# A change to a kernel

A Trainium2 kernel in raw Bass. Each change is traced through the code before it is run; then its result is given, and at the end why.

## The inputs

From the reference program:

~~~python
D_MODEL = 1024
BATCH = 1
SEQ = 512
DEPTH = 1
DEC_BATCH = 8
DEC_SEQ = 8
PAST_LEN = 2048
PAGE_SIZE = 128
N_HEADS = 8
HEAD_DIM = 128
HD_ATT = N_HEADS * HEAD_DIM
ATT_SCALE = HEAD_DIM ** -0.5
N_IDX_HEADS = 8
IDX_DIM = 64
IDX_SCALE = IDX_DIM ** -0.5 * N_IDX_HEADS ** -0.5
TOPK_MAX = 256
Q_BLOCK = 32
N_BUCKETS = 32
MAX_DISTANCE = 128
CHUNK = 128
SG_GROUPS = 8
SG_GROUP_DIM = 128
D_SG = SG_GROUPS * SG_GROUP_DIM
D_FF = 2816
CONV_W = 3
EPS = 1e-6
IN_SPLIT_SIZES = (HD_ATT, HD_ATT, HD_ATT, N_IDX_HEADS * IDX_DIM, N_IDX_HEADS, IDX_DIM, D_SG, D_SG, D_MODEL, D_MODEL)
W_IN_COLS = sum(IN_SPLIT_SIZES)
kernel_name = 'hybrid_dsa_gmlp_convffn_step'
_drawn_inputs = setup_inputs
def setup_inputs(seed: int = 0) -> dict:
    key = jax.random.key(seed)
    ks = jax.random.split(key, 24)
    f32 = jnp.float32
    n_pages = PAST_LEN // PAGE_SIZE
    n_used = DEC_BATCH * n_pages
    n_phys = n_used + n_used // 4
    def nrm(k, shape, scale=1.0):
        return jax.random.normal(k, shape, f32) * scale
    page_table = jax.random.permutation(ks[6], n_phys)[:n_used].reshape(DEC_BATCH, n_pages).astype(jnp.int32)
    return {
        'x_prompt': nrm(ks[0], (BATCH, SEQ, D_MODEL)),
        'x_sample': nrm(ks[1], (DEC_BATCH, DEC_SEQ, D_MODEL)),
        'cache_k': nrm(ks[2], (DEPTH, n_phys, PAGE_SIZE, N_HEADS, HEAD_DIM)),
        'cache_v': nrm(ks[3], (DEPTH, n_phys, PAGE_SIZE, N_HEADS, HEAD_DIM)),
        'cache_idx_k': nrm(ks[4], (DEPTH, n_phys, PAGE_SIZE, IDX_DIM)),
        'state_ffn_conv': nrm(ks[5], (DEPTH, DEC_BATCH, CONV_W - 1, 2 * D_FF)),
        'page_table': page_table,
        'rel_bias': nrm(ks[7], (N_BUCKETS, N_HEADS), 0.5),
        'norm_mix_g': 1.0 + nrm(ks[8], (DEPTH, D_MODEL), 0.05),
        'w_in': nrm(ks[9], (DEPTH, D_MODEL, W_IN_COLS), D_MODEL ** -0.5),
        'sg_norm_g': 1.0 + nrm(ks[10], (DEPTH, D_SG), 0.05),
        'sg_w_s': nrm(ks[11], (DEPTH, SG_GROUPS, CHUNK, CHUNK), CHUNK ** -0.5),
        'sg_b': 1.0 + nrm(ks[12], (DEPTH, SG_GROUPS, CHUNK), 0.05),
        'w_branch_a': nrm(ks[13], (DEPTH, HD_ATT, D_MODEL), HD_ATT ** -0.5),
        'w_branch_b': nrm(ks[14], (DEPTH, D_SG, D_MODEL), D_SG ** -0.5),
        'w_out': nrm(ks[15], (DEPTH, D_MODEL, D_MODEL), D_MODEL ** -0.5),
        'norm_ffn_g': 1.0 + nrm(ks[16], (DEPTH, D_MODEL), 0.05),
        'w_up': nrm(ks[17], (DEPTH, D_MODEL, 2 * D_FF), D_MODEL ** -0.5),
        'ffn_conv_w': nrm(ks[18], (DEPTH, CONV_W, 2 * D_FF), CONV_W ** -0.5),
        'ffn_conv_b': nrm(ks[19], (DEPTH, 2 * D_FF), 0.01),
        'w_down': nrm(ks[20], (DEPTH, D_FF, D_MODEL), D_FF ** -0.5),
        'norm_final_g': 1.0 + nrm(ks[21], (D_MODEL,), 0.05),
    }
def setup_inputs(seed=0):
    import zlib
    import numpy as np
    out = dict(_drawn_inputs(seed))
    spreads = {}
    factors = {'sg_b': 3.138, 'ffn_conv_b': 8.0}
    for name, (base, spread) in spreads.items():
        noise = np.random.default_rng([zlib.crc32(name.encode()), seed]).standard_normal(out[name].shape)
        drawn = base * np.exp(spread * noise) if base else spread * noise
        out[name] = jnp.asarray(drawn.astype(out[name].dtype))
    for name, factor in factors.items():
        out[name] = (out[name] * factor).astype(out[name].dtype)
    return out
~~~

## The kernel

This version passes the check below. Parts that the changes do not touch are left out, as marked.

~~~python
import math
from contextlib import ExitStack
import numpy as np
import concourse.bass as bass
from concourse import mybir
F32 = mybir.dt.float32
F32R = mybir.dt.float32r
I32 = mybir.dt.int32
ALU = mybir.AluOpType
ACT = mybir.ActivationFunctionType
AX_X = mybir.AxisListType.X
P = 128
D = 1024
KT = D // P
TP = 512
NB_, NS = 8, 8
TS = NB_ * NS
T = TP + TS
HALF = T // 2
R = 5
H, HD = 8, 128
IDX = 64
PAGE, NPAGES = 128, 16
PAST = PAGE * NPAGES
NKEY = PAST + NS
NPG = NPAGES + 1
NCOL = NPG * PAGE
FF = 2816
FB = FF // P
TOPK_P, TOPK_S = 128, 256
EPS = 1e-6
ATT_SCALE = HD ** -0.5
IDX_SCALE = IDX ** -0.5 * 8 ** -0.5
NEG = -float(2 ** 120)
MARK = -3.4028234663852886e38
ARENA = 16512
BIASW = 384
COL = dict(q=0, k=1024, v=2048, iq=3072, iw=3584, ik=3592, su=3656, sv=4680, ga=5704, gb=6728)
SP_OFF = [0, 128, 384, 768]
SP_COLS = 1280
_CONST = [('ident', 128), ('newcausal', 8), ('newblock', 64), ('caus', 128), ('bd', 64), ('rep', 64),
          ('swap', 128), ('dup', 128), ('selp', 512), ('selT', 256), ('hmask', 8), ('bucket', BIASW)]
KEPT = 6
# ... lines 44 to 47 left out
NCONST = _at
NKEPT = sum(w for _, w in _CONST[:KEPT])
def shape_constants():
    c = np.zeros((P, NCONST), np.float32)
    def put(name, a):
        o, w = COFF[name]
        a = np.asarray(a, np.float32).reshape(a.shape[0], -1)
        c[:a.shape[0], o:o + w] = a
# ... lines 56 to 73 left out
    put('newcausal', np.where(t[None, :] <= np.tile(t, NB_)[:, None], 0.0, NEG))
# ... lines 75 to 79 left out
    put('rep', (t[:, None] == np.tile(t, NB_)[None, :]).astype(np.float32))
# ... lines 81 to 87 left out
def hybrid_kernel(nc, x_prompt, x_sample, cache_k, cache_v, cache_idx_k, state_ffn_conv, page_table, rel_bias,
# ... lines 89 to 93 left out
    bias_scr = nc.dram_tensor("bias_scratch", (P, H, BIASW), F32, kind="Internal").ap()
    mask_scr = nc.dram_tensor("mask_scratch", (TS, NCOL), F32, kind="Internal").ap()
    sv_scr = nc.dram_tensor("sv_scratch", (R, P, D), F32, kind="Internal").ap()
    side_scr = {k: nc.dram_tensor(f"{k}_scratch", (P, KT, T), F32, kind="Internal").ap() for k in ('ga', 'gb', 'su')}
    x_scr = [nc.dram_tensor(f"x_scratch{i}", (P, KT, T), F32, kind="Internal").ap() for i in range(2)]
    class Singles:
        def __init__(self, banks):
            self.banks, self.fills, self.slots = banks, 0, {}
        def add(self, *name):
            self.slots[name] = (self.fills, self.fills % self.banks, self.fills // self.banks)
            self.fills += 1
    class Pairs:
        def __init__(self):
            self.uses, self.at, self.slots = [0, 0], 0, {}
        def add(self, *name, at=None):
            at = self.at if at is None else at
            self.slots[name] = (at, self.uses[at])
            self.uses[at] += 1
            self.at = 1 - at
# ... lines 113 to 115 left out
    SIDE_B = [(1, 1), (1, 1), (1, 1), (1, 1), (1, 2), (1, 2), (1, 2), (1, 2)]
    SIDE_K = [2, 5, 8, 11, 14]
    SIDE_V = [{8: 1}, {8: 1}, {8: 1}, {8: 1}, {8: 1}, {8: 1}, {8: 1}, {}]
    side_at, todo = {}, list(side)
    def put_side(place, n):
        side_at[place] = [todo.pop(0) for _ in range(n)]
# ... lines 122 to 125 left out
    for G in range(2):
        for kp in SIDE_K:
# ... lines 128 to 188 left out
    for G in range(2):
        for kp in range(NPG):
# ... lines 191 to 215 left out
    for kind in ('wb', 'out'):
# ... lines 217 to 234 left out
    NW, NH = 3, 2
    chunks, slot_value, chunk_list = {}, [0] * NW, []
    def add_chunk(name, loads, last_tile):
        n = len(chunk_list)
        slot_value[n % NW] += 16 * loads
        chunks[name] = (n, slot_value[n % NW])
        chunk_list.append((name, last_tile))
# ... lines 242 to 255 left out
    DOWN = [(0, 0), (1, 0), (0, 1), (1, 1)] + [(c, kh) for c in range(2, 8) for kh in range(2)]
# ... lines 257 to 259 left out
    with ctx:
        def at(name, off, words, dt=F32, rows=P):
            return nc.alloc_sbuf_tensor_at(name, [rows, words], dt, offset=ARENA + 4 * off)
        def blocks(a, n):
            return a.rearrange("p (n c) -> p n c", n=n)
        BLK = KT * T
# ... lines 266 to 280 left out
        ST = at("ST", o_st, 120)
        VT = at("VT", o_vt, 200)
        ones = at("ones", o_ones, P)
        PTAB = at("PTAB", o_ptab, NB_ * NPAGES, I32, 1)
        CST = at("CST", o_cst, NCONST)
        NBr = blocks(at("NBr", o_nbr, 272)[:, :], 2)
        W = [at(f"W{i}", o_w + 2048 * i, 2048) for i in range(NW)]
        WL = [at(f"WL{i}", o_w + 2048 * i, 2048, F32R) for i in range(NW)]
        WH = [at(f"WH{i}", o_wh + 2048 * i, 2048, F32R) for i in range(NH)]
        R1 = at("R1", o_r1, 9728)
        R2 = at("R2", o_r2, 4608)
        SR = at("SR", o_sr, NCOL)
        R3 = at("R3", o_r3, 7424)
        RB = at("RB", o_rb, 2048)
        IKWT = blocks(at("IKWT", o_ikw, 360)[:, :], 5)
        IWS = blocks(at("IWS", o_ikw + 360, 40)[:, :], 5)
        class Act:
            def __init__(self, name, hi, lo, n=KT):
                self.whole = blocks(at(name, lo, n * T)[:, :], n)
                self.hi = blocks(at(name + "_hi", hi, n * T, F32R)[:, :], n)
                self.lo = blocks(at(name + "_lo", lo, n * T, F32R)[:, :], n)
            def hi_block(self, k):
                return self.hi[:, k, :]
            def lo_block(self, k):
                return self.lo[:, k, :]
            def whole_block(self, k):
                return self.whole[:, k, :]
# ... lines 308 to 312 left out
        GAT = blocks(at("GAT", o_xl, BLK)[:, :], KT)
        GBT = blocks(at("GBT", o_xh, BLK)[:, :], KT)
# ... lines 315 to 317 left out
        SQ = [blocks(at(f"SQ{i}", o, BLK)[:, :], KT) for i, o in enumerate((o_xh, o_r1, o_x))]
        YN = SQ[2]
        xT = [xT0, xT1, xT2]
        oaT, obT, mT = oa.whole, ob.whole, mg.whole
        NG = 18
        GA = [[at(f"G{i}{s}", o, 2 * T * n, d) for i, (o, n) in enumerate(((o_r1, NG), (o_xh, FB - NG)))]
              for s, d in (("", F32), ("_hilo", F32R))]
        o_conv = o_r1 + 2 * T * NG
        CV = at("CV", o_conv, 4752)
        RSF = at("RSF", o_conv + 4752, T)
        STH = at("STH", o_tmp, 1496)
        STG = at("STG", o_tmp, 2 * T)
        stage = [STG[:, T * i:T * i + T] for i in range(2)]
        def gated(f, part):
            g, i = (0, f) if f < NG else (1, f - NG)
            return GA[1][g][:, 2 * T * i + T * part:2 * T * i + T * part + T]
        def gated_whole(f):
            g, i = (0, f) if f < NG else (1, f - NG)
            return GA[0][g][:, 2 * T * i + T:2 * T * i + 2 * T]
        def const(name, rows=P):
            o, w = COFF[name]
            return CST[0:rows, o:o + w]
        ident = const('ident')
        XL = blocks(R1[:, 0:5120], 5)
        BV = blocks(R1[:, 5120:8192], H)
        RBB = blocks(R1[0:32, 8192:9216], H)
        VR = blocks(R1[:, 9216:9472], 2)
        RBT = R1[0:32, 9472:9480]
        iqT = blocks(R2[:, 0:2304], 4)
        IKW = R2[:, 2304:2880]
        IKPAD = blocks(R2[:, 2880:3904], 2)
        MS = R3[:, 0:SP_COLS]
        IQB = blocks(R3[:, 1280:1792], 4)
        IQSW = blocks(R3[:, 1792:2048], 4)
        IKN = [R3[:, 2048 + 512 * i:2560 + 512 * i].rearrange("p (j a d) -> p j a d", j=4, a=2) for i in range(4)]
        IKT = [R3[:, 4096 + 512 * i:4608 + 512 * i] for i in range(2)]
        RL = [R3[:, 5120 + 512 * i:5632 + 512 * i] for i in range(2)]
        RL2 = [R3[:, 6144 + 512 * i:6656 + 512 * i] for i in range(2)]
        SWM = blocks(R3[:, 7168:7424], 4)
        IKNEW = blocks(ST[:, 0:32], 4)
        RLN = ST[:, 32:64]
        TMP32 = blocks(ST[:, 64:96], 4)
        IWC = ST[:, 96:100]
# ... lines 361 to 363 left out
        RS = [SR[:, 0:T], RSF[:, :], RSF[:, :]]
        S = SR[0:TS, :]
        BT = blocks(RB[:, 0:2048], H)
        qT = blocks(R2[:, :], H)
        V = blocks(R1[:, 0:4096], 4)
        kT = blocks(R1[:, 4096:8704], H)
        Vn = R1[:, 8704:9728]
        MB = R3[:, 1280:2560]
        L = [R3[:, 2560 + 1280 * i:3840 + 1280 * i] for i in range(2)]
        PT = blocks(R3[:, 5120:7168], 4)
        KO = [R3[:, 5120 + 1024 * i:6144 + 1024 * i] for i in range(2)]
        ring = [R1[:, 1024 * i:1024 * i + 1024] for i in range(8)]
        LS = blocks(R2[:, 0:2 * NCOL], 2)
        OS = [blocks(R2[:, 256 * i:256 * i + 256], 2) for i in range(2)]
        MG = SR
        QN = blocks(R1[:, 8192:8704], H)
        NBd = [R2[:, 4352:4608], at("NBd1", o_ikw, 256)[:, :]]
        PTs = R3[:, 0:2 * NCOL].rearrange("p (g k c) -> p g k c", g=2, k=NPG)
        QB = R3[:, 4352:6400].rearrange("p (g h j c) -> p g h j c", g=2, h=H, j=4)
        kTn = blocks(R3[:, 6400:7424], H)
        KR = [blocks(R1[:, 4096 * i:4096 * i + 4096], 4) for i in range(2)]
        KTB = [a.rearrange("p (n k r) -> p n k r", n=16, r=4) for a in (RB[:, 0:2048], R3[:, 0:2048], R3[:, 2048:4096])]
        SV = blocks(R1[:, 4608:9728], 5)
        SG = R3[:, 0:1024]
        SB = blocks(R3[:, 1024:2048], 8)
        WS = blocks(R3[:, 2048:3072], 8)
        WT = blocks(R3[:, 3072:4096], 8)
        BD = blocks(R3[0:TS, 4096:4608], 8)
        TMPS = [SR[:, 576 * i:576 * i + 576] for i in range(2)]
        JUNK = SR[:, 1152:2176]
        HPb = [[CV[:, 594 * (2 * i + k):594 * (2 * i + k) + 594] for k in range(2)] for i in range(2)]
        CB = [[CV[:, 2376 + 592 * (2 * i + k):2968 + 592 * (2 * i + k)] for k in range(2)] for i in range(2)]
        SRAW = blocks(R1[:, 5760:6528], 6)
        STT_ = STH[:, 0:704]
        HCP = STH[:, 704:792]
        HCS = STH[:, 792:1496]
        CO = blocks(RB[:, 0:896], 7)
        YO = blocks(R1[:, 0:1024 * R], R)
        MX = [ST[:, 24 + 16 * i:28 + 16 * i] for i in range(2)]
        NM = [ST[:, 28 + 16 * i:32 + 16 * i] for i in range(2)]
        SU = [ST[:, 32 + 16 * i:36 + 16 * i] for i in range(2)]
        RC = [ST[:, 36 + 16 * i:40 + 16 * i] for i in range(2)]
        SS = ST[:, 60:65]
        EARLY = ST[:, 112:114]
        PS = ctx.enter_context(nc.psum_tensor("PS", [P, 8, 512], F32))
        sems = {}
        def S_(name):
            if name not in sems:
                sems[name] = ctx.enter_context(nc.semaphore(name))
            return sems[name]
        single_filled = S_("single_filled")
        pair_filled = [S_(f"pair_filled{i}") for i in range(2)]
        single_drained = [S_(f"single_drained{i}") for i in range(4)]
        pair_drained = [S_(f"pair_drained{i}") for i in range(2)]
        weights_in = [S_(f"weights_in{i}") for i in range(NW)]
        idx_in = [[S_(f"idx_pages_in{a}_{i}") for i in range(4)] for a in range(2)]
        page_in = [S_(f"page_in{i}") for i in range(8)]
        block = ctx.enter_context(nc.Block())
        def bank(*n):
            return PS[:, 4 + single.slots[n][1], :]
        def pbank(*n):
            return PS[:, 2 * pair.slots[n][0]:2 * pair.slots[n][0] + 2, :]
        def ptile(*n):
            return pbank(*n)[:, :, 0:HALF]
        def halves(a):
            return a.rearrange("p (a t) -> p a t", a=2)
        def filled(e, *n):
            if n in single.slots:
                e.wait_ge(single_filled, single.slots[n][0] + 1)
            else:
                at, use = pair.slots[n]
                e.wait_ge(pair_filled[at], use + 1)
        def drained(e, *n):
            if n in single.slots:
                e.wait_ge(single_drained[single.slots[n][1]], single.slots[n][2] + 1)
            else:
                at, use = pair.slots[n]
                e.wait_ge(pair_drained[at], use + 1)
        def claim(e, *n):
            if n in single.slots:
                _, k, use = single.slots[n]
                if use:
                    e.wait_ge(single_drained[k], use)
            else:
                k, use = pair.slots[n]
                if use:
                    e.wait_ge(pair_drained[k], use)
        def drains(*n):
            return single_drained[single.slots[n][1]] if n in single.slots else pair_drained[pair.slots[n][0]]
        def width(r):
            return P if r < 4 else TS
        def chunk_used(e, n):
            name, last_tile = chunk_list[n]
            if name[0] == 'dn' and name[2] == 0:
                e.wait_ge(S_("down_halves"), name[1] + 1)
            else:
                filled(e, *last_tile)
        def page_freed(e, seq):
            if seq < 8:
                if seq == 0:
                    filled(e, 'pv', H - 1)
                    e.wait_ge(S_("v_stored"), 32)
                if seq == 4:
                    e.wait_ge(S_("ring_free"), 1)
                return
            G, kind, n = seq // 128, seq // 64 % 2, seq % 64
            if kind == 0 and n >= 8:
                e.wait_ge(S_("k_transposed"), 32 * G + 2 * (n // 4 - 1))
            elif kind == 0:
                e.wait_ge(S_("v_pages_used"), 64 * G - 4 + 4 * (n // 4))
            elif n < 8:
                e.wait_ge(S_("k_transposed"), 32 * G + 30 + 2 * (n // 4))
            else:
                e.wait_ge(S_("v_pages_used"), 64 * G + n - 7)
        def next_chunk(tile):
            n = chunk_of(tile)
            return chunk_list[n + NW][0] if chunk_list[n][1] == tile else None
        def chunk_of(tile):
            return chunks[(tile[0], tile[1])][0] if tile[0] == 'sv' else chunks[(tile[0], tile[1] // 2)][0]
        def chunk_words(name):
            return {'ikw': 72 * KT, 'dn': 11 * P}.get(name[0], 256 * KT)
        POOL_SPLITS = ('k', 'v', 'sv')
        low_count, counts = {}, [0, 0]
        for name, _ in chunk_list:
# ... lines 488 to 490 left out
        def split_low(e, *name):
            n, c = chunks[name][0], chunk_words(name)
            e.wait_ge(S_("high_ready"), n + 1)
            e.tensor_tensor(WL[n % NW][:, 0:c], W[n % NW][:, 0:c], WH[n % NH][:, 0:c].bitcast(F32),
                            ALU.subtract).then_inc(low_count[name][0], 1)
        def down_splits(c):
            return (4 + c,) if c < 2 else (2 * c + 2, 2 * c + 3) if c < 7 else ()
        def split_after(split):
            first, seen = {}, set()
# ... lines 500 to 512 left out
            def after(*tile):
                for n in first.get(tile, ()):
                    if n + 1 < len(chunk_list):
                        split(*chunk_list[n + 1][0])
            return after
        def page_id(e, b, kp):
            return e.value_load(PTAB[0:1, b * NPAGES + kp:b * NPAGES + kp + 1], min_val=0, max_val=n_phys - 1)
        def idx_pages(e, s, a):
            kc, p = s // 4, s % 4
            for j in range(4):
                v = page_id(e, 2 * p + a, 4 * kc + j)
                e.dma_start(IKN[s % 4][:, j, a, :], cache_idx_k[0, bass.ds(v, 1), :, :].rearrange("o p d -> (o p) d"))\
                    .then_inc(idx_in[a][s % 4], 16)
        @block.sync
        def _(sp):
            w_in_v = w_in[0].rearrange("(k p) n -> p k n", p=P)
            def load_chunk(name):
                n = chunks[name][0]
                slot = n % NW
                if n >= NW:
# ... lines 533 to 583 left out
            for k in ('k', 'v', 'sv'):
                for i in range(4):
                    if (k, i) != ('k', 0) and (k, i) != ('sv', 3):
                        load_chunk((k, i))
            def side_loads(*place):
                for tile in side_at.get(place, ()):
                    name = next_chunk(tile)
                    if name:
                        load_chunk(name)
            for h in range(H):
                for i in range(2):
                    side_loads('B', h, i)
            def load_page(seq):
                if seq >= 256:
                    return
                G, kind, n = seq // 128, seq // 64 % 2, seq % 64
                page_freed(sp, seq)
                if kind == 0:
                    bb, kp = n % 4, n // 4
                    v = page_id(sp, 4 * G + bb, kp)
                    sp.dma_start(KR[kp % 2][32 * bb:32 * bb + 32, :, :],
                                 cache_k[0, bass.ds(v, 1)].rearrange("o (k r) h d -> k (o r) (h d)", r=4))\
                        .then_inc(page_in[seq % 8], 16)
                else:
                    v = page_id(sp, 4 * G + n // 16, n % 16)
                    sp.dma_start(ring[seq % 8], cache_v[0, bass.ds(v, 1)].rearrange("o p h d -> (o p) (h d)"))\
                        .then_inc(page_in[seq % 8], 16)
            def load_quad(seq):
                for i in ((0, 2, 1, 3) if seq // 64 % 2 == 0 else range(4)):
                    load_page(seq + i)
            load_quad(0)
            load_quad(4)
            side_loads('start')
            for G in range(2):
                for kp in range(NPAGES):
                    load_quad(128 * G + 4 * kp + 8)
                    if kp:
                        side_loads('K', G, kp - 1)
                side_loads('K', G, NPAGES - 1)
                side_loads('softmax', G, 0)
                side_loads('softmax', G, 1)
                for b in range(4):
                    for kp in range(NPG):
                        if kp < NPAGES:
                            load_page(128 * G + 64 + 16 * b + kp + 8)
                        side_loads('V', G, b, kp)
            side_loads('end')
            filled(sp, *side[-1])
            for i in range(2):
                sp.wait_ge(S_(f"side_stored{i}"), 16 * len(side) // 2)
            for i in range(4):
# ... lines 635 to 638 left out
            sp.dma_start(SV[0:TS, 4, :], sv_scr[4, 0:TS, :]).then_inc(S_("sv_back"), 16)
            sp.dma_start(SG, bass.AP(sg_norm_g.tensor, 0, [[0, P], [1, 1024]])).then_inc(S_("sg_in"), 16)
            sp.dma_start(SB, bass.AP(sg_b.tensor, 0, [[0, P], [1, 1024]]).rearrange("p (g t) -> p g t", g=8))\
                .then_inc(S_("sg_in"), 16)
            sp.dma_start(WS, sg_w_s[0].rearrange("g t s -> t g s")).then_inc(S_("ws_in"), 16)
# ... lines 644 to 689 left out
        def _(pool):
            steps = [0]
            def link(ins):
                steps[0] += 1
                ins.then_inc(S_("pool_step"), 1)
                pool.wait_ge(S_("pool_step"), steps[0])
# ... lines 696 to 710 left out
            pool.wait_ge(S_("bias_out"), 16)
            pool.dma_start(BT, bass.AP(bias_scr.tensor, 127, [[H * BIASW - 1, P], [BIASW, H], [1, 256]]))\
                .then_inc(S_("bt_in"), 16)
            for g in range(2):
                for j in range(4):
                    for b in range(4):
                        pool.dma_start(NBr[32 * j + 8 * b:32 * j + 8 * b + 8, g, :],
                                       bass.AP(bias_scr.tensor, 127 + (4 * g + j) * BIASW,
                                               [[H * BIASW - 1, 8], [1, 136]])).then_inc(S_("nbr_in"), 16)
            drained(pool, 'ikw')
# ... lines 721 to 746 left out
            def bias_mask(h):
                if h:
                    drained(pool, 'pl', h - 1, 3)
                pool.tensor_tensor(MB[:, 0:128], MS[:, 0:128], BT[:, h, 128:256], ALU.add)
                for r in range(1, 4):
                    o = SP_OFF[r] + P * (r - 1)
                    if r > 1:
                        pool.tensor_scalar(MB[:, SP_OFF[r]:o], MS[:, SP_OFF[r]:o], BT[:, h, 0:1], None, ALU.add)
                    last = pool.tensor_tensor(MB[:, o:o + 256], MS[:, o:o + 256], BT[:, h, :], ALU.add)
                last.then_inc(S_("bias_mask_ready"), 1)
# ... lines 757 to 765 left out
            for h in range(1, H):
                bias_mask(h)
                if h % 2 and h < 7:
                    split_low(pool, 'sv', (h + 1) // 2)
            filled(pool, 'pv', H - 1)
            drained(pool, 'pv', H - 1)
            pool.wait_ge(S_("k_stored0"), 48)
            pool.wait_ge(S_("k_stored1"), 32)
            pool.memset(QB, 0.0).then_inc(S_("queries_cleared"), 1)
            link(pool.memset(kTn[:, :, TS:P], 0.0))
            link(pool.tensor_copy(kTn[:, :, 0:TS], kT[:, :, TP:T]))
            link(pool.tensor_copy(QN, qT[:, :, TP:T]))
            pool.memset(ST[0:1, 110:111], 0.0).then_inc(S_("ring_free"), 1)
            pool.wait_ge(S_("sample_mask"), 1)
            pool.dma_start(mask_scr, S).then_inc(S_("mask_out"), 16)
            pool.wait_ge(S_("mask_out"), 16)
            for j in range(4):
                pool.dma_start(MG[32 * j:32 * j + 32, :], mask_scr[0:32, :]).then_inc(S_("mask_in0"), 16)
            pool.wait_ge(S_("sample_queries"), 1)
            pool.wait_ge(S_("nbr_in"), 16 * 32)
            pool.wait_ge(S_("stored_pool"), 32)
            for g in range(2):
                pool.tensor_scalar(NBd[g][:, 0:128], NBr[:, g, 0:128], NBr[:, g, 0:1], None, ALU.subtract)
                pool.tensor_scalar(NBd[g][:, 128:192].rearrange("p (b t) -> p b t", b=8),
                                   NBr[:, g, None, 128:136].broadcast_to([P, 8, 8]), NBr[:, g, 0:1], None,
                                   ALU.subtract)
                pool.memset(NBd[g][:, 192:256], 0.0).then_inc(S_("new_bias"), 1)
            drained(pool, 'kl', 0, NPG - 1)
            for j in range(4):
                pool.dma_start(MG[32 * j:32 * j + 32, :], mask_scr[32:64, :]).then_inc(S_("mask_in1"), 16)
            pool.wait_ge(S_("ws_in"), 16)
            pool.affine_select(out=WS, in_=WS, pattern=[[0, 8], [-1, P]], compare_op=ALU.is_ge, fill=0.0,
                               base=0, channel_multiplier=1).then_inc(S_("ws_causal"), 1)
            pool.wait_ge(S_("sv_normed"), 1)
            pool.dma_start(sgv_sample[0].rearrange("b s d -> (b s) d"), SV[0:TS, 4, :]).then_inc(S_("stored_pool"), 16)
            pool.wait_ge(S_("su_back"), 16)
            for g in range(8):
# ... lines 803 to 808 left out
            def squares_sum(i):
                for k in range(1, 7):
                    pool.wait_ge(S_("squares_act"), (0, 4, 12)[i] + k + 1)
                    pool.tensor_tensor(SQ[i][:, 0, :], SQ[i][:, 0, :], SQ[i][:, k, :], ALU.add)\
                        .then_inc(S_("squares_summed"), 1)
                    pool.wait_ge(S_("squares_summed"), 6 * i - 6 + k)
# ... lines 815 to 842 left out
        def _(pe):
            def done(ins, *n):
                ins.then_inc(single_filled if n in single.slots else pair_filled[pair.slots[n][0]], 1)
            def split(name, width, nk=KT):
                n = chunks[name][0]
                pe.wait_ge(*low_count[name])
                return (blocks(WH[n % NH][:, 0:nk * width], nk), blocks(WL[n % NW][:, 0:nk * width], nk))
            def products(out, wts, cols, x, k, n, tokens, first, last):
                hi, lo = wts
                pe.matmul(out, hi[:, k, cols], x.hi_block(n)[:, tokens], start=first, stop=False)
                pe.matmul(out, hi[:, k, cols], x.lo_block(n)[:, tokens], start=False, stop=False)
                return pe.matmul(out, lo[:, k, cols], x.hi_block(n)[:, tokens], start=False, stop=last)
            def project3(name, wts, cols, x, ready=None):
                claim(pe, *name)
                m = cols.stop - cols.start
                for a in range(2):
                    for k in range(KT):
                        if ready and a == 0:
                            ready(k)
                        last = products(ptile(*name)[0:m, a, :], wts, cols, x, k, k,
                                        slice(HALF * a, HALF * a + HALF), k == 0, k == KT - 1)
                done(last, *name)
            def column(c):
                return slice(P * (c % 2), P * (c % 2) + P)
            def rms_sum(i, k):
                if i and k == 0:
                    pe.wait_ge(S_("squares_summed"), 6 * i)
                elif i or k < 4:
# ... lines 871 to 880 left out
            def row_tile(kind, c, r):
                hi, lo = split((kind, c), 256)
                claim(pe, kind, c, r)
                out, t = pbank(kind, c, r)[0:width(r), 0, 0:256], slice(P * r, P * r + width(r))
                for k in range(KT):
                    pe.matmul(out, xn1.hi_block(k)[:, t], hi[:, k, :], start=(k == 0), stop=False)
                    pe.matmul(out, xn1.hi_block(k)[:, t], lo[:, k, :], start=False, stop=False)
                    last = pe.matmul(out, xn1.lo_block(k)[:, t], hi[:, k, :], start=False, stop=(k == KT - 1))
                done(last, kind, c, r)
            def column_tile(kind, c):
                project3((kind, c), split((kind, c // 2), 256), column(c), xn1)
            def sides(*place):
                for tile in side_at.get(place, ()):
                    (row_tile if tile[0] == 'sv' else column_tile)(*tile)
# ... lines 895 to 999 left out
            def prompt_logits(h):
                for r in range(4):
                    claim(pe, 'pl', h, r)
                    done(pe.matmul(bank('pl', h, r)[:, 0:P * (r + 1)], qT[:, h, P * r:P * r + P],
                                   kT[:, h, 0:P * (r + 1)], start=True, stop=True), 'pl', h, r)
# ... lines 1005 to 1032 left out
            for G in range(2):
                for kp in range(NPAGES):
                    if (G, kp) == (0, 0):
                        pe.wait_ge(S_("sample_queries"), 1)
# ... lines 1037 to 1068 left out
                drained(pe, 'st', G, 1, 4)
                for b in range(4):
                    claim(pe, 'o', G, b)
                    for kp in range(NPG):
                        if kp < NPAGES:
                            seq = 128 * G + 64 + 16 * b + kp
                            pe.wait_ge(page_in[seq % 8], 16 * (seq // 8 + 1))
                            page = ring[seq % 8]
                        else:
                            page = Vn[:, :]
                        for u in range(2):
                            for j in range(4):
                                h = 4 * u + j
                                last = pe.matmul(bank('o', G, b)[32 * j:32 * j + 32, HD * u:HD * u + HD],
                                                 PTs[:, u, kp, 32 * j:32 * j + 32], page[:, HD * h:HD * h + HD],
                                                 start=(kp == 0 and u == 0), stop=(kp == NPG - 1),
                                                 skip_group_check=True)
                        if kp < NPAGES:
                            last.then_inc(S_("v_pages_used"), 1)
                        else:
# ... lines 1089 to 1140 left out
            def down(c, kh):
# ... lines 1142 to 1144 left out
                for a in range(2):
                    out, t = ptile('dn', c)[:, a, :], slice(HALF * a, HALF * a + HALF)
                    for k in range(11):
                        n = 11 * kh + k
                        if c == 0 and a == 0:
                            pe.wait_ge(S_("act_ready"), n + 1)
                        pe.matmul(out, hi[:, k, :], gated(n, 0)[:, t], start=(n == 0), stop=False)
# ... lines 1152 to 1180 left out
        def _(act):
            def split_high(*name):
                n, value = chunks[name]
                act.wait_ge(weights_in[n % NW], value)
                if n >= NH:
                    chunk_used(act, n - NH)
                c = chunk_words(name)
                act.activation(WH[n % NH][:, 0:c], W[n % NW][:, 0:c], ACT.Copy).then_inc(S_("high_ready"), 1)
            def square(i, kind, c):
                if kind:
                    drained(act, kind, c)
                act.activation(SQ[i][:, c, :], xT[i][:, c, :], ACT.Square).then_inc(S_("squares_act"), 1)
            def root(i):
                drained(act, 'rms', i, 0)
                drained(act, 'rms', i, 1)
                act.activation(RS[i], RS[i], ACT.Sqrt).then_inc(S_("rms_root"), 1)
            def high(x, k, ready, value, signal):
                act.wait_ge(S_(ready), value)
                act.activation(x.hi_block(k), x.whole_block(k), ACT.Copy).then_inc(S_(signal), 1)
# ... lines 1200 to 1217 left out
            def sides(*place):
                for tile in side_at.get(place, ()):
                    side_tile(*tile)
            def query(c):
                after('q', c)
                filled(act, 'q', c)
                act.activation(halves(qT[:, c, :]), ptile('q', c), ACT.Copy, scale=ATT_SCALE).then_inc(drains('q', c), 1)
# ... lines 1225 to 1254 left out
            for s in range(18):
# ... lines 1256 to 1260 left out
                if 1 <= s < 17:
# ... lines 1262 to 1268 left out
                    act.activation(RL2[(s - 1) % 2], bank('s1', s - 1), ACT.Relu).then_inc(drains('s1', s - 1), 1)
                if s % 2 == 1 and s < 16:
                    query(s // 2)
            filled(act, 's1n')
# ... lines 1273 to 1278 left out
            for r in range(R):
                for q in range(2):
                    filled(act, 'kt', r, q)
                    if r >= 2 and q == 0:
                        act.wait_ge(S_(f"k_stored{r % 2}"), 16 * (r // 2))
                    act.activation(KO[r % 2][0:width(r), 512 * q:512 * q + 512], bank('kt', r, q)[0:width(r)],
                                   ACT.Copy).then_inc(drains('kt', r, q), 1)
            def prompt_exp(h):
                act.wait_ge(S_("max_ready"), h + 1)
                for r in range(4):
                    n, o = P * (r + 1), SP_OFF[r]
                    last = act.activation(L[h % 2][:, o:o + n], L[h % 2][:, o:o + n], ACT.Exp,
                                          bias=NM[h % 2][:, r:r + 1], accum_out=SU[h % 2][:, r:r + 1])
                last.then_inc(S_("exp_done"), 1)
# ... lines 1293 to 1322 left out
            for G in range(2):
                for bb in range(4):
                    for j in range(4):
                        t = TP + 32 * G + 8 * bb
                        last = act.activation(QB[32 * bb:32 * bb + 32, G, :, j, 8 * bb:8 * bb + 8],
                                              qT[32 * j:32 * j + 32, :, t:t + 8], ACT.Copy)
            last.then_inc(S_("sample_queries"), 1)
            sides('start')
            for G in range(2):
                for kp in range(NPAGES):
                    sides('K', G, kp)
                act.wait_ge(S_("sample_max"), G + 1)
                for g in range(2):
                    act.activation(LS[:, g, :], LS[:, g, :], ACT.Exp, bias=NM[0][:, g:g + 1],
                                   accum_out=SU[0][:, g:g + 1]).then_inc(S_("sample_exp"), 1)
# ... lines 1338 to 1380 left out
            def gated_high(f):
                act.wait_ge(S_("act_whole"), f + 1)
                act.activation(gated(f, 0), gated_whole(f), ACT.Copy).then_inc(S_("act_high"), 1)
            for f in range(FB):
                for k in range(2):
# ... lines 1386 to 1393 left out
                    act.activation(hp[:, 514:594].rearrange("p (b c) -> p b c", b=8)[:, :, 2:10],
                                   pt[:, 1, TP - HALF:HALF].rearrange("p (b c) -> p b c", b=8), ACT.Copy)\
                        .then_inc(drains('up', f, k), 1)
                    if k == 1 and f:
                        gated_high(f - 1)
                    drained(act, 'up', f, k)
# ... lines 1400 to 1419 left out
        def _(dve):
            steps = [0]
            def link(ins):
                steps[0] += 1
                ins.then_inc(S_("dve_step"), 1)
                dve.wait_ge(S_("dve_step"), steps[0])
            def low(x, k, ready, value, signal):
                dve.wait_ge(S_(ready), value)
                dve.tensor_tensor(x.lo_block(k), x.whole_block(k), x.hi_block(k).bitcast(F32), ALU.subtract)\
                    .then_inc(S_(signal), 1)
            after = split_after(lambda *name: split_low(dve, *name) if name[0] not in POOL_SPLITS else None)
            def squares_low():
                for k in range(4, 8):
                    dve.tensor_tensor(SQ[0][:, k, :], xT0[:, k, :], xT0[:, k, :], ALU.mult)\
                        .then_inc(S_("squares_dve"), 1)
# ... lines 1435 to 1441 left out
                def whole(k):
                    dst = YN if i == 2 else (xn1, xn2)[i].whole
                    dve.scalar_tensor_tensor(dst[:, k, :], xT[i][:, k, :], VT[:, gcol + k:gcol + k + 1], RS[i],
                                             ALU.mult, ALU.mult).then_inc(S_("xn_whole"), 1)
# ... lines 1446 to 1493 left out
            def prompt_best(r):
                n, o = P * (r + 1), SP_OFF[r]
                for k in range(TOPK_P // 8):
                    link(dve.max(MAX8P, MS[:, o:o + n]))
                    link(dve.match_replace(MS[:, o:o + n], MAX8P, MS[:, o:o + n], MARK))
                dve.tensor_scalar(MS[:, o:o + n], MS[:, o:o + n], MARK, NEG, ALU.not_equal, ALU.mult)\
                    .then_inc(S_("prompt_mask"), 1)
# ... lines 1501 to 1530 left out
            def sample_best(n):
                for _ in range(min(n, rounds[0])):
                    rounds[0] -= 1
                    link(dve.max(MAX8, S[:, 0:NKEY]))
                    link(dve.match_replace(S[:, 0:NKEY], MAX8, S[:, 0:NKEY], MARK))
            sample_best(18)
            def prompt_max(h):
                dve.wait_ge(S_("bias_mask_ready"), h + 1)
                for r in range(4):
                    n, o = P * (r + 1), SP_OFF[r]
                    filled(dve, 'pl', h, r)
                    dve.tensor_tensor_reduce(out=L[h % 2][:, o:o + n], in0=bank('pl', h, r)[:, 0:n], in1=MB[:, o:o + n],
                                             scale=1.0, scalar=MARK, op0=ALU.add, op1=ALU.max,
                                             accum_out=MX[h % 2][:, r:r + 1]).then_inc(drains('pl', h, r), 1)
                drained(dve, 'pl', h, 3)
                dve.tensor_scalar(NM[h % 2], MX[h % 2], -1.0, None, ALU.mult).then_inc(S_("max_ready"), 1)
# ... lines 1547 to 1565 left out
            dve.tensor_tensor(S[:, PAST:PAST + TS].rearrange("p (b t) -> p b t", b=8),
                              const('newblock', TS).rearrange("p (b t) -> p b t", b=8),
                              M8[:, None, :].broadcast_to([TS, 8, 8]), ALU.add).then_inc(S_("sample_mask"), 1)
            def splits(*place):
                for tile in side_at.get(place, ()):
                    after(*tile)
            splits('start')
            for G in range(2):
                def logits(kp):
                    filled(dve, 'kl', G, kp)
                    if kp == 0:
                        dve.wait_ge(S_(f"mask_in{G}"), 64)
                    for g in range(2):
                        last = dve.scalar_tensor_tensor(LS[:, g, P * kp:P * kp + P],
                                                        bank('kl', G, kp)[:, P * g:P * g + P],
                                                        NBr[:, g, 0:1], MG[:, P * kp:P * kp + P], ALU.add, ALU.add)
                    last.then_inc(drains('kl', G, kp), 1)
                def transposed(kp):
                    for bb in range(4):
                        seq = 128 * G + 4 * kp + bb
                        dve.wait_ge(page_in[seq % 8], 16 * (seq // 8 + 1))
                    for u in range(2):
                        n = 2 * kp + u
                        if n in (1, 2):
                            if G == 0:
                                filled(dve, 'pv', H - 1)
                            else:
                                filled(dve, 'o', 0, 3)
                        if n >= 3:
                            if n % 2 == 0:
                                filled(dve, 'kl', G, (n - 3) // 2)
                            else:
                                dve.wait_ge(S_("k_half_used"), 16 * G + (n - 3) // 2 + 1)
                        elif G and n == 0:
                            filled(dve, 'kl', 0, NPAGES - 1)
                        dve.transpose(KTB[n % 3].rearrange("p n k r -> p r n k"), KR[kp % 2][:, :, 512 * u:512 * u + 512]
                                      .rearrange("p r (n d) -> p r n d", n=16))\
                            .then_inc(S_("k_transposed"), 1)
                for kp in range(NPAGES):
                    transposed(kp)
                    if kp >= 2:
# ... lines 1607 to 1631 left out
                for b in range(4):
                    for kp in range(NPAGES):
                        splits('V', G, b, kp)
                    filled(dve, 'o', G, b)
# ... lines 1636 to 1640 left out
                    last.then_inc(drains('o', G, b), 1)
                    splits('V', G, b, NPAGES)
            for k in range(8):
                low(oa, k, "oa_high", k + 1, "oa_split")
# ... lines 1645 to 1704 left out
            def residual(kind, x, back, c):
                filled(dve, kind, c)
                dve.wait_ge(S_(back), 16)
                dve.tensor_tensor(halves(x[:, c, :]), halves(x[:, c, :]), ptile(kind, c), ALU.add)\
                    .then_inc(drains(kind, c), 1)
# ... lines 1710 to 1719 left out
            def gated_low(f):
                dve.wait_ge(S_("act_high"), f + 1)
                dve.tensor_tensor(gated(f, 1), gated_whole(f), gated(f, 0).bitcast(F32), ALU.subtract)\
                    .then_inc(S_("act_ready"), 1)
# ... lines 1724 to 1763 left out
def window(c):
    return bass.AP(c.tensor, c.offset + 514, [c.ap[0], [10, 8], [1, 8]])
_INS = ['x_prompt', 'x_sample', 'cache_k', 'cache_v', 'cache_idx_k', 'state_ffn_conv', 'page_table', 'rel_bias',
        'norm_mix_g', 'w_in', 'sg_norm_g', 'sg_w_s', 'sg_b', 'w_branch_a', 'w_branch_b', 'w_out', 'norm_ffn_g',
        'w_up', 'ffn_conv_w', 'ffn_conv_b', 'w_down', 'norm_final_g']
_OUTS = [(1, TP, D), (NB_, NS, D), (1, 1, TP, H, HD), (1, 1, TP, H, HD), (1, 1, TP, IDX), (1, 1, 2, 2 * FF),
         (1, NB_, NS, H, HD), (1, NB_, NS, H, HD), (1, NB_, NS, IDX), (1, NB_, 2, 2 * FF), (1, NB_, NS, D)]
def kernel(**inputs):
# ... lines 1772 to 1775 left out
    for name in _INS:
        a = np.ascontiguousarray(inputs[name])
        arrays[f"in_{name}"] = a
        args.append(nc.dram_tensor(f"in_{name}", a.shape, mybir.dt.from_np(a.dtype), kind="ExternalInput").ap())
    c = shape_constants()
    arrays["in_consts"] = c
    args.append(nc.dram_tensor("in_consts", c.shape, F32, kind="ExternalInput").ap())
    for i, shape in enumerate(_OUTS):
        args.append(nc.dram_tensor(f"out_{i}", shape, F32, kind="ExternalOutput").ap())
# ... lines 1785 to 1788 left out
~~~

## The check

Each version is built for the chip and then run in the instruction-level simulator with its race detector on. The run must end, and the outputs must be finite and agree with the reference within bounds. A version can fail by a data race, a semaphore race, a deadlock, NaN or inf, wrong values, a read of memory that it has not written, or a refusal by the build. The simulator fills memory that was never written with NaN and refuses most reads of bytes that still belong to an earlier tile. The race detector takes semaphore waits and drains, with what follows from them, as order. Queue order serves between TensorE's matmuls and transposes, except in the row-tile case below; on another engine it does not order a compute instruction's write after an earlier compute instruction's read, whatever the distance. It also counts as data races, when nothing orders them, two engines on one PSUM bank and 32-partition quadrant, reads included; two matmuls from different row tiles of one tiling mode into one bank and quadrant; and two Pool instructions in which different Q7 cores both read or both write the same 16 partitions, the cores being counted from each operand's start partition. A wait on an engine's compute instruction covers its earlier compute instructions. Most reads of SBUF or PSUM bytes last written under another tensor's name are refused, padding included.

## Change 1, to the kernel above

~~~diff
--- before.py
+++ after.py
@@ -523,6 +523,21 @@
                 v = page_id(e, 2 * p + a, 4 * kc + j)
                 e.dma_start(IKN[s % 4][:, j, a, :], cache_idx_k[0, bass.ds(v, 1), :, :].rearrange("o p d -> (o p) d"))\
                     .then_inc(idx_in[a][s % 4], 16)
+        def load_page(e, seq):
+            if seq >= 256:
+                return
+            G, kind, n = seq // 128, seq // 64 % 2, seq % 64
+            page_freed(e, seq)
+            if kind == 0:
+                bb, kp = n % 4, n // 4
+                v = page_id(e, 4 * G + bb, kp)
+                e.dma_start(KR[kp % 2][32 * bb:32 * bb + 32, :, :],
+                            cache_k[0, bass.ds(v, 1)].rearrange("o (k r) h d -> k (o r) (h d)", r=4))\
+                    .then_inc(page_in[seq % 8], 16)
+            else:
+                v = page_id(e, 4 * G + n // 16, n % 16)
+                e.dma_start(ring[seq % 8], cache_v[0, bass.ds(v, 1)].rearrange("o p h d -> (o p) (h d)"))\
+                    .then_inc(page_in[seq % 8], 16)
         @block.sync
         def _(sp):
             w_in_v = w_in[0].rearrange("(k p) n -> p k n", p=P)
@@ -593,24 +608,9 @@
             for h in range(H):
                 for i in range(2):
                     side_loads('B', h, i)
-            def load_page(seq):
-                if seq >= 256:
-                    return
-                G, kind, n = seq // 128, seq // 64 % 2, seq % 64
-                page_freed(sp, seq)
-                if kind == 0:
-                    bb, kp = n % 4, n // 4
-                    v = page_id(sp, 4 * G + bb, kp)
-                    sp.dma_start(KR[kp % 2][32 * bb:32 * bb + 32, :, :],
-                                 cache_k[0, bass.ds(v, 1)].rearrange("o (k r) h d -> k (o r) (h d)", r=4))\
-                        .then_inc(page_in[seq % 8], 16)
-                else:
-                    v = page_id(sp, 4 * G + n // 16, n % 16)
-                    sp.dma_start(ring[seq % 8], cache_v[0, bass.ds(v, 1)].rearrange("o p h d -> (o p) (h d)"))\
-                        .then_inc(page_in[seq % 8], 16)
             def load_quad(seq):
-                for i in ((0, 2, 1, 3) if seq // 64 % 2 == 0 else range(4)):
-                    load_page(seq + i)
+                for i in range(2 if seq // 64 % 2 == 0 else 4):
+                    load_page(sp, seq + i)
             load_quad(0)
             load_quad(4)
             side_loads('start')
@@ -625,7 +625,9 @@
                 for b in range(4):
                     for kp in range(NPG):
                         if kp < NPAGES:
-                            load_page(128 * G + 64 + 16 * b + kp + 8)
+                            seq = 128 * G + 64 + 16 * b + kp + 8
+                            if seq // 64 % 2 or seq % 4 < 2:
+                                load_page(sp, seq)
                         side_loads('V', G, b, kp)
             side_loads('end')
             filled(sp, *side[-1])
@@ -772,15 +774,14 @@
             pool.wait_ge(S_("k_stored0"), 48)
             pool.wait_ge(S_("k_stored1"), 32)
             pool.memset(QB, 0.0).then_inc(S_("queries_cleared"), 1)
+            load_page(pool, 2)
+            load_page(pool, 3)
             link(pool.memset(kTn[:, :, TS:P], 0.0))
             link(pool.tensor_copy(kTn[:, :, 0:TS], kT[:, :, TP:T]))
             link(pool.tensor_copy(QN, qT[:, :, TP:T]))
             pool.memset(ST[0:1, 110:111], 0.0).then_inc(S_("ring_free"), 1)
-            pool.wait_ge(S_("sample_mask"), 1)
-            pool.dma_start(mask_scr, S).then_inc(S_("mask_out"), 16)
-            pool.wait_ge(S_("mask_out"), 16)
-            for j in range(4):
-                pool.dma_start(MG[32 * j:32 * j + 32, :], mask_scr[0:32, :]).then_inc(S_("mask_in0"), 16)
+            load_page(pool, 6)
+            load_page(pool, 7)
             pool.wait_ge(S_("sample_queries"), 1)
             pool.wait_ge(S_("nbr_in"), 16 * 32)
             pool.wait_ge(S_("stored_pool"), 32)
@@ -790,9 +791,15 @@
                                    NBr[:, g, None, 128:136].broadcast_to([P, 8, 8]), NBr[:, g, 0:1], None,
                                    ALU.subtract)
                 pool.memset(NBd[g][:, 192:256], 0.0).then_inc(S_("new_bias"), 1)
+            for kp in range(2, NPAGES):
+                load_page(pool, 4 * kp + 2)
+                load_page(pool, 4 * kp + 3)
             drained(pool, 'kl', 0, NPG - 1)
             for j in range(4):
                 pool.dma_start(MG[32 * j:32 * j + 32, :], mask_scr[32:64, :]).then_inc(S_("mask_in1"), 16)
+            for kp in range(NPAGES):
+                load_page(pool, 128 + 4 * kp + 2)
+                load_page(pool, 128 + 4 * kp + 3)
             pool.wait_ge(S_("ws_in"), 16)
             pool.affine_select(out=WS, in_=WS, pattern=[[0, 8], [-1, P]], compare_op=ALU.is_ge, fill=0.0,
                                base=0, channel_multiplier=1).then_inc(S_("ws_causal"), 1)
@@ -1327,7 +1334,12 @@
                         last = act.activation(QB[32 * bb:32 * bb + 32, G, :, j, 8 * bb:8 * bb + 8],
                                               qT[32 * j:32 * j + 32, :, t:t + 8], ACT.Copy)
             last.then_inc(S_("sample_queries"), 1)
+            act.wait_ge(S_("sample_mask"), 1)
+            act.dma_start(mask_scr, S).then_inc(S_("mask_out"), 16)
             sides('start')
+            act.wait_ge(S_("mask_out"), 16)
+            for j in range(4):
+                act.dma_start(MG[32 * j:32 * j + 32, :], mask_scr[0:32, :]).then_inc(S_("mask_in0"), 16)
             for G in range(2):
                 for kp in range(NPAGES):
                     sides('K', G, kp)
~~~

### Trace

1. Hunks in order.
 (a) `load_page` moves out of `sync` and takes an engine `e`; it still calls `page_freed(e, seq)` and increments `page_in[seq % 8]`.
 (b) `load_quad` on sync issues only pages 0 and 1 of a K quad, and all four of a V quad.
 (c) The V loop on sync skips K pages with `seq % 4 >= 2`.
 (d) Pool gains pages 2 and 3 after the QB memset, and 6 and 7 after `ring_free`. It loses the `sample_mask` wait, the mask store, the `mask_out` wait and the `mask_in0` loads.
 (e) Pool gains K pages 4kp+2 and 4kp+3 for kp 2..15 before the kl drain, and for G=1 after `mask_in1`.
 (f) Act gains the `sample_mask` wait, the mask store, the `mask_out` wait and four `mask_in0` loads around `sides('start')`.

2. Coverage of pages. Quads 0 and 4: sync issues 0, 1, 4, 5 and pool 2, 3, 6, 7. In the G=0 loop, kp=0 gives quad 8, with sync on 8 and 9 and pool on 10 and 11. At kp=13 the quad is 60; at kp=14 it is 64, a V quad, so sync issues all four. In the V loop with G=0, b=3, kp=8, seq is 64+48+8+8 = 128, and sync keeps 128, 129, 132, 133; pool issues 130, 131, 134, 135. For G=1 the last seq is 256 or more, which returns. Each page is issued exactly once.

3. Does sharing `page_in[2]` between two queues let one increment meet another's wait? Page 66 (V, n=2) waits `k_transposed >= 30`, which follows DVE's `transposed(14)`; that waited for seqs 56 to 59, so page 58 has landed. Page 70 (n=6) waits 32, after page 62. In G=1, page 130 waits `v_pages_used >= 60`, so V pages 64..123 were used, page 122 among them. Page 134 waits 64, which covers 126. In the middle, page 10 waits `k_transposed >= 2`, which needed page 2. The increments per slot stay serial.

4. Are the buffers free for the later pool pages? Page 4kp+2 writes `KR[kp % 2]`, last read by `transposed(kp-2)`; `2 * (n // 4 - 1)` is 2(kp-1), the count after both halves of kp-2. For G=1, KR[0] lies under ring slots 0..3; the wait for 60 covers their last uses, 120..123. KR[1] needs 64, which covers slots 4..7. Those are ordered.

5. Pages 6 and 7 write KR[1] = R1[:, 4096:8192], formerly kT. `page_freed` has a wait only for `seq == 4`, namely `ring_free`, so it gives 6 and 7 none. Pool itself has executed three `link` calls, each waiting for completion, before them. The kTn copy from `kT[:, :, TP:T]` has therefore finished. PE's reads of kT for the logits precede pv of the last head, which pool waited for. QN begins at 8192, beyond KR[1]. This one holds through pool's own `pool_step` waits.

6. Pages 2 and 3: `KR[0][64:96]` and `[96:128]`, over R1[:, 0:4096]. That memory is `V = blocks(R1[:, 0:4096], 4)`, the prompt's values. Who still reads it? PE in the pv products, and the transfers that store V to the output and signal `v_stored`. The deciding lines are

 `if seq == 0:` / `filled(e, 'pv', H - 1)` / `e.wait_ge(S_("v_stored"), 32)`.

 For seq 2 and 3 neither branch runs, and `page_freed` returns with no wait. Before the change sync issued 0, 2, 1, 3, so the wait taken for seq 0 stood ahead of 2 and 3 on the same sequencer. Now pool issues them.

7. Does pool hold that order by another route? Its waits just before are `filled(pool, 'pv', H - 1)`, `drained(pool, 'pv', H - 1)`, `k_stored0` at 48 and `k_stored1` at 32. The pv waits cover PE's reads of V. The k_stored waits cover the KO stores, which are other transfers with other semaphores. A store of V is known to have finished reading only by its own semaphore: the Trainium skill's page "DMA: Bandwidth & Descriptors" says completion is not FIFO per issuing engine and that nothing orders DMAs across the 16 engines. Sync's pass through `v_stored` is carried to pool by nothing: the first pool wait that follows any page of sync's is later (`k_transposed` for page 10). PE's pv results do not depend on the store either. The lines that issue the V store are left out, but the only printed wait on `v_stored` is the one in `page_freed` for seq 0. A DMA write of R1 partitions 64..127 is thus unordered with a DMA read of the same bytes.

8. The mask on act. S is complete at `sample_mask`, signalled by DVE's last write; the wait covers DVE's earlier ones. The store to `mask_scr` is followed by the `mask_out` wait before MG (the same SR memory) is overwritten. DVE waits `mask_in0` at 64 at kp 0. Pool's later read of `mask_scr[32:64]` has lost its direct `mask_out` wait; `drained(pool, 'kl', 0, NPG - 1)` follows DVE's `mask_in0` wait, which follows act's `mask_out` wait. Closed transitively, including the rewrite of MG.

9. Deadlock? Act now waits `sample_mask` before `sides('start')`. DVE signals it before `splits('start')`, so the printed order needs no later act step. Pool now blocks on `k_transposed` before `mask_in1`: DVE's transposes for kp need pages from sync and from pool's preceding iterations, and `new_bias` is already posted. Pool then waits on `v_pages_used`, after `mask_in1`, and the G=0 V phase needs pages from sync alone. The printed pool splits, sv 1 to 3, come earlier, in the loop that calls `bias_mask`. No cycle appears.

10. Legality: plain DMAs from pool and act are permitted; `page_id` uses the passed engine for its load. No operand changes shape.

11. Weighing: page counts, semaphore counts, mask order and progress all close. What stays open is the write of pages 2 and 3 into V's memory, because the `v_stored` wait stayed with seq 0 on sync while those pages went to pool. It does not depend on timing for a detector that works from waits and drains; an unseen wait or drain could close it. The forecast is a data race on R1 between the first pool page loads and the V stores.

Verdict before the run: it fails with a data race (chance of passing: 22 in 100).

### Result

The version failed with a data race.

~~~text
RaceCondition: Single-core race (core 0)
WRITE(R1_63) without proper synchronization with prior op READ(R1_63) that updates v_stored to 16, but this WRITE only waited on v_stored >= 0. Both are SDMA packets (numbered per (queue, engine) ring, over the whole run, in the order their producers registered them): prior is packets on SWDGE queue 0 (qPoolDynamic) engines 0,1,2,3,4,5,6,7,8,9,10,11,12,13,14,15 (#105 on engine 0); current is packets on SWDGE queue 0 (qPoolDynamic) engines 0,1,2,3,4,5,6,7,8,9,10,11,12,13,14,15 (#107 on engine 0): the two DMAs spray these bytes over their engines differently (or the simulator does not know which [cut]
Prior Instruction I-5174 :  PL DMACopy wait:S[pair_drained0]>=22 out=[dt.float32@out_3_set:[[1024, 128], [131072, 4], [1, 1024]]] in=[dt.float32@R1_63_set:[[9728, 128], [1024, 4], [1, 1024]]] queue=qPoolDynamic mode=Copy oob_is_err=True cce_op=AluOpType.bypass single_packet=False ant_dge_precooked=False  update:S[v_stored]+=16
Current Instruction I-5251 :  PL DMACopy out=[dt.float32@R1_63_set+622592:[[9728, 32], [1, 4096]], R64[Pool_bcreg0_lo:Pool_bcreg0_hi]] in=[dt.float32@in_cache_k_set:R[Pool_tmp_5249][[4096, 32], [1, 4096]], R64[Pool_bcreg0_lo:Pool_bcreg0_hi]] queue=qPoolDynamic mode=Copy oob_is_err=True cce_op=AluOpType.bypass single_packet=False ant_dge_precooked=False  update:S[page_in2]+=16
~~~

## Trying a fix

Steps 6 and 7 found this fault. I-5174 is the V store, whose `v_stored` wait is missing before I-5251, the `page_in2` load of seq 2 into `KR[0]`; the message's tail is cut. Pool must wait for 32 before seq 2, which also covers seq 3; seq 6 and 7 follow in program order.

~~~diff
--- before.py
+++ after.py
@@ -461,5 +461,5 @@
         def page_freed(e, seq):
             if seq < 8:
-                if seq == 0:
+                if seq in (0, 2):
                     filled(e, 'pv', H - 1)
                     e.wait_ge(S_("v_stored"), 32)
~~~

Seq 2 now waits for both V stores at the full count of 32 before pool issues its page, and sync keeps its own wait at seq 0. The stores are already issued on the pool queue, so the wait adds no cycle. The remaining risk is a second fault that this one hid: the mask chain moved to act, the lost `sample_mask` wait on pool, or the later pool pages. The printed waits close each of these, so a pass is likely. Chance of passing: 82 in 100.

The patched version stopped with an error in the simulator.

~~~text
RuntimeError: Attempt to update semaphore #122 page_in2 but it's being used by a software dma
~~~

### A second try, on top of the first

The race on `v_stored` is gone and a second fault that it hid now shows. The simulator refuses an update of `page_in2` because a software DMA uses it. Pool's K pages increment `page_in[seq % 8]` by software DMA for slots 2, 3, 6 and 7, and sync's V pages, from seq 66 on, increment the same four by hardware DMA; `load_page(pool, 2)` and its siblings set this off. The message names no updater, so sync is the likely one. A repair has to give each kind of DMA its own semaphores. Pool's two pages of a quad share one, chosen by `kp % 2`, and reach 32 together. Each group G adds eight uses of it. On slots 2, 3, 6 and 7, `page_in` then counts V pages alone, eight per G; slots 0, 1, 4 and 5 keep their counts.

~~~diff
--- before.py
+++ after.py
@@ -419,4 +419,5 @@
         idx_in = [[S_(f"idx_pages_in{a}_{i}") for i in range(4)] for a in range(2)]
         page_in = [S_(f"page_in{i}") for i in range(8)]
+        pool_page_in = [S_(f"pool_page_in{i}") for i in range(2)]
         block = ctx.enter_context(nc.Block())
         def bank(*n):
@@ -524,4 +525,11 @@
                 e.dma_start(IKN[s % 4][:, j, a, :], cache_idx_k[0, bass.ds(v, 1), :, :].rearrange("o p d -> (o p) d"))\
                     .then_inc(idx_in[a][s % 4], 16)
+        def page_arrival(seq):
+            turn = 8 * (seq // 128) + seq // 8 % 8 + 1
+            if seq % 4 < 2:
+                return page_in[seq % 8], 16 * (seq // 8 + 1)
+            if seq // 64 % 2 == 0:
+                return pool_page_in[seq // 4 % 2], 32 * turn
+            return page_in[seq % 8], 16 * turn
         def load_page(e, seq):
             if seq >= 256:
@@ -534,5 +542,5 @@
                 e.dma_start(KR[kp % 2][32 * bb:32 * bb + 32, :, :],
                             cache_k[0, bass.ds(v, 1)].rearrange("o (k r) h d -> k (o r) (h d)", r=4))\
-                    .then_inc(page_in[seq % 8], 16)
+                    .then_inc(page_arrival(seq)[0], 16)
             else:
                 v = page_id(e, 4 * G + n // 16, n % 16)
@@ -1080,5 +1088,5 @@
                         if kp < NPAGES:
                             seq = 128 * G + 64 + 16 * b + kp
-                            pe.wait_ge(page_in[seq % 8], 16 * (seq // 8 + 1))
+                            pe.wait_ge(*page_arrival(seq))
                             page = ring[seq % 8]
                         else:
@@ -1596,5 +1604,5 @@
                     for bb in range(4):
                         seq = 128 * G + 4 * kp + bb
-                        dve.wait_ge(page_in[seq % 8], 16 * (seq // 8 + 1))
+                        dve.wait_ge(*page_arrival(seq))
                     for u in range(2):
                         n = 2 * kp + u
~~~

No page semaphore is now shared between pool and sync. DVE waits for both pool pages of a quad, and the next quad on that semaphore is issued only after `k_transposed` shows that wait passed. For V, slot reuse still follows `v_pages_used`. Two more semaphores must fit the 256 on the core, of which some are reserved, which is likely since the named one is 122. The remaining risks are an unseen use of `page_in` in left-out lines and a third fault in the parts of the run not yet reached. Chance of passing: 80 in 100.

The patched version passed the check.

The pass bears out both repairs together: the `v_stored` wait for seq 2, and page semaphores that pool and sync no longer share. It cures without undoing a moved load, though it was not run on a chip. The forecast's "only after `k_transposed`" is false for seq 130 and 134, which wait on `v_pages_used` at 60 and 64. That both V stores are pool's rests on left-out lines; the message shows one. The first try's "The printed waits close each of these" was wrong about the later pool pages, since no wait changes which kinds of DMA update `page_in`.

## Why change 1 failed

Before the change, sync issued 0, 2, 1, 3, so page 0's wait for `v_stored` also covered 2 and 3. The deciding rule, that a queue does not order two DMAs across the 16 DMA engines, while a wait on the first one's completion semaphore before the second does, comes from the Trainium skill's DMA page and the message.

The second fault has its own rule, which comes from the simulator's refusal: a semaphore that a software DMA uses may not be updated from elsewhere in the way that a shared `page_in` was. Serial increments do not satisfy it. Before the change sync issued the printed page loads alone, so each `page_in` had one kind of DMA. No message shows what a chip would do with the shared semaphore.

A chip can be harmed by the first fault. Both DMAs are on pool's queue, and within one engine's ring a later write does come after an earlier read. But the message says that they spray these bytes over their engines differently, or that the simulator does not know how (its end is cut), and that page says nothing orders DMAs across the 16 engines. The store could then send cache keys to out_3. How often that would happen was not measured.

The trace in hindsight. The forecast of a data race was right. Step 6 decided it, and step 7 found no other order in the printed lines. Step 7's "only by its own semaphore" is too strict: on one ring an earlier packet's read also comes before a later packet's write. That does not help here, where the bytes may be on different engines.

Recounted and correct: seq 128 at b=3, kp=8; waits of 30 and 32 for pages 66 and 70; 60 and 64 for pages 130 and 134; 2(kp-1) for later K pages, to which `page_freed` adds 32 when G=1.

Steps 6 and 7 rested on left-out lines for the V store. The message settles that it reads R1, updates `v_stored` and is issued by pool itself, which still gives no order across engines.

Step 3 asked whether the increments stay serial, but not whether software and hardware DMAs may share a semaphore. The second run refused that, so step 11 was wrong to leave the V store as the only open point.

The pass of the patched version supports steps 8 and 9, whose mask and progress lines it keeps. It does not test step 3's sharing, which it removes.

To carry over. When some loads of a group move to another engine's queue, check for each first moved load whether its buffer-free wait was inherited from an earlier load on the old queue, including waits on stores that still read the buffer. Sharing a DMA queue with that store does not replace its completion semaphore where the two DMAs may move the same bytes on different engines. Check also that no semaphore is then updated by both software and hardware DMAs.
